# A change to a kernel

A Trainium2 kernel in raw Bass. Each change is traced through the code before it is run; then its result is given, and at the end why.

## The inputs

From the reference program:

~~~python
D_MODEL = 1024
BATCH = 1
SEQ = 256
DEPTH = 2
N_EVEN = (DEPTH + 1) // 2
N_ODD = DEPTH // 2
MEM_LEN = 256
NORM_EPS = 1e-6
MLA_HEADS = 8
MLA_NOPE = 64
MLA_ROPE = 32
MLA_QK = MLA_NOPE + MLA_ROPE
MLA_V = 64
MLA_Q_RANK = 384
MLA_KV_RANK = 256
ROPE_BASE = 10000.0
Q_BLOCK = 128
RW_HEADS = 8
RW_HEAD = 64
RW_DIM = RW_HEADS * RW_HEAD
RW_DECAY_LORA = 64
RW_AAA_LORA = 64
RW_GATE_LORA = 128
RW_LN_EPS = 64e-5
MLA_IN = MLA_Q_RANK + MLA_KV_RANK + MLA_ROPE
RW_IN = 3 * RW_DIM + RW_DECAY_LORA + RW_AAA_LORA + RW_GATE_LORA
EVEN_IN = MLA_IN + RW_IN
EVEN_MIX = MLA_HEADS * MLA_V + RW_DIM
SSM_INNER = 2 * D_MODEL
SSM_HEAD = 64
SSM_HEADS = SSM_INNER // SSM_HEAD
SSM_GROUPS = 4
SSM_STATE = 128
SSM_CONV = 4
SSM_CHUNK = 256
SSM_CONV_DIM = SSM_INNER + 2 * SSM_GROUPS * SSM_STATE
ODD_IN = SSM_INNER + SSM_CONV_DIM + SSM_HEADS
X_HEADS = 4
X_HEAD = 128
X_DIM = X_HEADS * X_HEAD
FFN_HIDDEN = -((-8 * D_MODEL) // (3 * 256)) * 256
EPS = 1e-6
CONV_WIDTH = 4
LRU_BLOCKS = 8
def setup_inputs(seed=0):
    out = dict(first_inputs(seed))
    for name, value in second_inputs(seed + 1).items():
        if name != "x":
            out[name + "_2"] = value
    return out
def setup_inputs(seed=0):
    import zlib
    import numpy as np
    out = dict(_drawn_inputs(seed))
    spreads = {}
    factors = {'mla_q_norm': 3.19,
     'mla_q_hnorm': 3.383,
     'mla_k_hnorm': 4.449,
     'xa_norm_x': 3.919,
     'xa_norm_mem': 2.769,
     'xa_q_hnorm': 3.499,
     'xa_k_hnorm': 3.944,
     'ln_mix_2': 2.69,
     'ln_ffn_2': 2.677,
     'e_lru_b_a_2': 8.0,
     'e_lru_b_i_2': 4.09,
     'e_q_norm_2': 8.0,
     'e_k_norm_2': 8.0,
     'e_sinks_2': 24.368,
     'o_out_norm_2': 21.594}
    for name, (base, spread) in spreads.items():
        noise = np.random.default_rng([zlib.crc32(name.encode()), seed]).standard_normal(out[name].shape)
        drawn = base * np.exp(spread * noise) if base else spread * noise
        out[name] = jnp.asarray(drawn.astype(out[name].dtype))
    for name, factor in factors.items():
        out[name] = (out[name] * factor).astype(out[name].dtype)
    return out
~~~

## The kernel

This version passes the check below. Parts that the changes do not touch are left out, as marked.

~~~python
from contextlib import ExitStack
import numpy as np
import concourse.bass as bass
from concourse import mybir
F32 = mybir.dt.float32
F32R = mybir.dt.float32r
I32 = mybir.dt.int32
U32 = mybir.dt.uint32
ALU = mybir.AluOpType
ACT = mybir.ActivationFunctionType
AX = mybir.AxisListType.X
P = 128
T = 256
TT = T // P
D = 1024
KD = D // P
# ... lines 17 to 21 left out
SLOTS = 4
SLOT = 4096
UNIT = 6144
# ... lines 25 to 28 left out
def shape_constants():
# ... lines 30 to 56 left out
    at, where = 0, {}
    for name, a in parts.items():
        where[name] = (at, a.shape[1])
        at += a.shape[1]
    return np.concatenate([np.asarray(a, np.float32) for a in parts.values()], 1), where
CONSTANTS, CONST_AT = shape_constants()
class Lane:
    def __init__(self, new_semaphore, engine):
        self.new_semaphore, self.engine, self.sem, self.count = new_semaphore, engine, None, 0
    def enter(self, stage):
        self.sem, self.count = self.new_semaphore(f"{stage}_{self.engine}_done"), 0
    def tick(self):
        self.count += 1
        return self.sem, 1
    def at(self):
        return self.sem, self.count
class Bank:
    def __init__(self, ap):
# ... lines 75 to 81 stand in the diff
            return ctx.enter_context(nc.semaphore(name))
        def sb(name, cols, dt=F32):
            return ctx.enter_context(nc.sbuf_tensor(name, [P, cols], dt))
        consts = sb("consts", CONSTANTS.shape[1])
        h_sb = sb("h", TT * D)
        xT_base = nc.sbuf_base
        xT_sb = sb("xT", KD * T)
        memT_sb = sb("memT", KD * T)
        ring_base = nc.sbuf_base
        ring = sb("ring", SLOTS * SLOT)
        ring_low = nc.alloc_sbuf_tensor_at("ring_low", [P, SLOTS * SLOT], F32R, offset=ring_base)
        SMALL = 1560
        small = sb("small_tensors", SMALL)
        small_top = [0]
        ARENA = 27040 - SMALL
        arena_base = nc.sbuf_base
        arena = sb("arena", ARENA)
# ... lines 99 to 103 left out
        x_low = in_three(nc.alloc_sbuf_tensor_at("x_low", [P, KD * T], F32R, offset=arena_base + 4 * (ARENA - KD * T)))
        x_parts = (x_high, x_low)
        PIECES, PIECE = 6, 1024
        piece_ring = nc.alloc_sbuf_tensor_at("pieces_high", [P, PIECES * PIECE], F32R,
                                             offset=arena_base + 4 * (ARENA - KD * T - PIECES * PIECE))
# ... lines 109 to 123 left out
        slots = [Slot(ring[:, s * SLOT:(s + 1) * SLOT], ring_low[:, s * SLOT:(s + 1) * SLOT], new_semaphore(f"ring{s}_landed")) for s in range(SLOTS)]
        slot_turn = [0]
        top = [0]
        def room(cols, dt=F32):
            ap = arena[:, top[0]:top[0] + cols]
            top[0] += cols
            assert top[0] <= ARENA, top[0]
            return ap if dt == F32 else ap.bitcast(dt)
        def split_room(name, cols):
            top[0] = -(-top[0] // 8) * 8
            tensor = nc.alloc_sbuf_tensor_at(name, [P, cols], F32R, offset=arena_base + 4 * top[0])
            top[0] += cols
            assert top[0] <= ARENA, top[0]
# ... lines 137 to 142 left out
        def room3(n, m):
            return room(n * m).rearrange("p (n m) -> p n m", m=m)
        V, S, M, G = (Lane(new_semaphore, n) for n in ("vector", "scalar", "tensor", "gpsimd"))
        block = ctx.enter_context(nc.Block())
        waited = {}
# ... lines 148 to 154 left out
        def enter(stage, keep=0):
            before = [lane.at() for lane in (V, S, M, G) if lane.count]
            for lane in (V, S, M, G):
                lane.enter(stage)
            @block.vector
            def _(dve):
                for due in unseen(dve, before):
                    dve.wait_ge(*due)
            @block.scalar
            def _(act):
                for due in unseen(act, before):
                    act.wait_ge(*due)
            @block.tensor
            def _(pe):
                for due in unseen(pe, before):
                    pe.wait_ge(*due)
            @block.gpsimd
            def _(pool):
                for due in unseen(pool, before):
# ... lines 174 to 181 stand in the diff
                ap = small[:, small_top[0]:small_top[0] + cols]
                small_top[0] += cols
                assert small_top[0] <= SMALL, small_top[0]
# ... lines 185 to 190 stand in the diff
                return dst
            def rows(self, src, n):
                return self.load(self.space(n), src.partition_broadcast(P))
            def cols(self, src, n):
# ... lines 195 to 203 stand in the diff
            @block.sync
            def _(sp):
                for due in unseen(sp, slot.free):
                    sp.wait_ge(*due)
                sp.dma_start(view, src.rearrange("(k p) n -> p k n", p=shape3[0])).then_inc(slot.sem, 16)
            slot.loads += 1
            return slot, view, low, (slot.sem, 16 * slot.loads)
        def transpose_tiles(src, n_k, ready, dst, gain=None, gain_ready=None):
            marks = []
            for k0 in range(0, n_k, 2):
                ks = range(k0, min(k0 + 2, n_k))
                bank = take_bank()
                @block.tensor
                def _(pe):
                    for due in unseen(pe, bank.free, ready):
                        pe.wait_ge(*due)
                    for k in ks:
                        for t in range(TT):
                            at = (k - k0) * T + t * P
                            last = pe.transpose(bank.ap[:, at:at + P], src[:, t, k * P:(k + 1) * P], ident)
                    last.then_inc(*M.tick())
                turned = M.at()
                if gain is None:
                    @block.scalar
                    def _(act):
                        act.wait_ge(*turned)
                        act.copy(dst[:, k0:k0 + len(ks), :],
                                 bank.ap[:, 0:len(ks) * T].rearrange("p (k t) -> p k t", t=T)).then_inc(*S.tick())
                    bank.free = S.at()
                else:
                    @block.vector
                    def _(dve):
# ... lines 236 to 238 left out
                        for k in ks:
                            dve.tensor_scalar(dst[:, k, :], bank.ap[:, (k - k0) * T:(k - k0 + 1) * T],
# ... lines 241 to 243 left out
        def transpose_split(src, n_k, ready, high, low, gain, gain_ready):
            for k0 in range(0, n_k, 2):
# ... lines 246 to 248 left out
                def _(pe):
                    for due in unseen(pe, bank.free, ready):
                        pe.wait_ge(*due)
                    for k in ks:
                        for t in range(TT):
                            at = (k - k0) * T + t * P
                            last = pe.transpose(bank.ap[:, at:at + P], src[:, t, k * P:(k + 1) * P], ident)
# ... lines 256 to 270 left out
                def _(dve):
# ... lines 272 to 274 left out
                    for k in ks:
                        rest = high[:, k, :].bitcast(F32)
                        if gain is None:
                            dve.tensor_tensor(low[:, k, :], part(k), rest, ALU.subtract).then_inc(*V.tick())
                        else:
                            dve.scalar_tensor_tensor(out=low[:, k, :], in0=part(k), scalar=gain[:, k:k + 1], in1=rest,
                                                     op0=ALU.mult, op1=ALU.subtract).then_inc(*V.tick())
# ... lines 282 to 285 left out
            def _(pool):
                for due in unseen(pool, ready):
                    pool.wait_ge(*due)
                pool.tensor_tensor(x, x, const("minus_half")[:, 0:n], ALU.pow).then_inc(*G.tick())
            return G.at()
        def row_rstd(src, n, ready, eps=EPS):
# ... lines 292 to 294 left out
            def _(act):
                for due in unseen(act, ready):
                    act.wait_ge(*due)
                for t in range(TT):
                    for due in unseen(act, S.at() if t else None):
                        act.wait_ge(*due)
                    act.activation(square, src[:, t, :], ACT.Square, accum_out=rstd[:, t:t + 1]).then_inc(*S.tick())
            summed = S.at()
            @block.vector
            def _(dve):
                dve.wait_ge(*summed)
                dve.tensor_scalar(rstd, rstd, 1.0 / n, eps, ALU.mult, ALU.add).then_inc(*V.tick())
            return rstd, reciprocal_root(rstd, TT, V.at())
        def norm_rows(src, n, ready, eps=EPS):
            rstd, have = row_rstd(src, n, ready, eps)
            scaled = room3(TT, n)
            @block.vector
            def _(dve):
                dve.wait_ge(*have)
                for t in range(TT):
                    dve.tensor_scalar(scaled[:, t, :], src[:, t, :], rstd[:, t:t + 1], None,
                                      ALU.mult).then_inc(*V.tick())
            return scaled, V.at()
        def norm_turned(src, n, ready, dst, gain, gain_ready):
            scaled, have = norm_rows(src, n, ready)
            if not isinstance(dst, tuple):
                return transpose_tiles(scaled, n // P, have, dst, gain, gain_ready)
            return transpose_split(scaled, n // P, have, *dst, gain, gain_ready)
        def project(lhs, n_k, w, n_cols, ready, take, first_col=0, rows=P):
            chunk = 512 if n_k <= 8 else 256
            for c0 in range(0, n_cols, chunk):
                n = min(chunk, n_cols - c0)
                slot, view, _, landed = load_weights(w[:, first_col + c0:first_col + c0 + n], (rows, n_k, n))
# ... lines 328 to 340 left out
        def split_piece(view, low_view, shape, landed, after=None):
# ... lines 342 to 346 left out
            def _(act):
                for due in unseen(act, landed, piece_free[at], after):
                    act.wait_ge(*due)
                act.copy(high, view).then_inc(*S.tick())
            rounded = S.at()
            def take_rest():
                if at % 2 or not on_pool[0]:
                    @block.vector
                    def _(dve):
                        dve.wait_ge(*rounded)
                        dve.tensor_tensor(low_view, view, high.bitcast(F32), ALU.subtract).then_inc(*V.tick())
                    return V.at()
                @block.gpsimd
                def _(pool):
                    pool.wait_ge(*rounded)
                    pool.tensor_tensor(low_view, view, high.bitcast(F32), ALU.subtract).then_inc(*G.tick())
# ... lines 363 to 369 left out
        def project_parts(lhs, n_k, w, n_cols, ready, take, first_col=0, after=None, during={}):
            rows = P
# ... lines 372 to 378 left out
            def split_one(i):
# ... lines 380 to 382 left out
                _, view, low, landed = slot_of_chunk[c0]
# ... lines 384 to 386 left out
            for i, (c0, n, k0, k1) in enumerate(pieces):
# ... lines 388 to 390 left out
                slot, _, low, _ = slot_of_chunk[c0]
# ... lines 392 to 408 left out
        def project_few(w, first_col, n, ready, dst):
            slot, view, low, landed = load_weights(w[:, first_col:first_col + n], (P, KD, n))
# ... lines 411 to 424 left out
            def _(act):
                act.wait_ge(*have)
                act.copy(turned_sb[0:n, :], bank.ap[0:n, 0:T]).then_inc(*S.tick())
# ... lines 428 to 439 left out
            def _(dve):
                dve.wait_ge(*have)
                dve.tensor_copy(dst, bank2.ap[:, 0:TT * n].rearrange("p (t n) -> p t n", t=TT)).then_inc(*V.tick())
# ... lines 443 to 445 left out
        def copy_out(dst):
            def take(ps, mark, t, c0, n):
                flip[0] += 1
                if flip[0] % 2:
                    @block.scalar
                    def _(act):
                        act.wait_ge(*mark)
                        act.copy(dst[:, t, c0:c0 + n], ps).then_inc(*S.tick())
                    return S.at()
                @block.vector
                def _(dve):
                    dve.wait_ge(*mark)
                    dve.tensor_copy(dst[:, t, c0:c0 + n], ps).then_inc(*V.tick())
# ... lines 459 to 462 left out
            def _(dve):
                dve.wait_ge(*mark)
                dve.tensor_tensor(h[:, t, c0:c0 + n], h[:, t, c0:c0 + n], ps, ALU.add).then_inc(*V.tick())
# ... lines 466 to 480 left out
        def head_norm(x, n_heads, width, ready, gain, scratch):
            r, have = per_head_rstd(x, n_heads, width, ready, True, EPS, scratch)
            @block.vector
            def _(dve):
                dve.wait_ge(*have)
                dve.tensor_tensor(x, x, r.unsqueeze(2).to_broadcast([P, n_heads, width]), ALU.mult).then_inc(*V.tick())
                dve.wait_ge(*V.at())
                dve.tensor_tensor(x, x, gain.unsqueeze(1).to_broadcast([P, n_heads, width]), ALU.mult).then_inc(*V.tick())
            return V.at()
        def rotate(x1, x2, cos, sin, shape, ready, scratch):
            a1, a2 = scratch
            @block.vector
            def _(dve):
# ... lines 494 to 501 left out
                dve.tensor_tensor(x1, x1, a1, ALU.subtract).then_inc(*V.tick())
                dve.tensor_tensor(x2, x2, a2, ALU.add).then_inc(*V.tick())
            return V.at()
        def attention(q, k, v, heads, d, dv, scale, y, ready, mask=None, causal=False, sink=None):
# ... lines 506 to 523 left out
                def _(act):
                    for due in unseen(act, turned, qk_used.get(i - 2)):
                        act.wait_ge(*due)
                    act.copy(qk[0:d, :], bank.ap[0:d, :]).then_inc(*S.tick())
# ... lines 528 to 596 left out
                def _(act):
                    for due in unseen(act, turned, pt_used.get(i - 2)):
                        act.wait_ge(*due)
                    act.copy(b["pt"], bank.ap).then_inc(*S.tick())
                bank.free = S.at()
                turned_p[i] = S.at()
            def values(i):
# ... lines 604 to 619 left out
                def _(dve):
# ... lines 621 to 623 left out
                    dve.tensor_tensor(y(i), bank.ap[:, 0:TT * dv].rearrange("p (t n) -> p t n", t=TT),
                                      sm["sum"].unsqueeze(2).to_broadcast([P, TT, dv]), ALU.mult).then_inc(*V.tick())
# ... lines 626 to 632 left out
        def invert(groups):
            r4 = lambda ap: ap.rearrange("p (g n) -> p g n", g=4)
            wide = lambda ap: ap.unsqueeze(1).to_broadcast([P, 4, P])
            for g in groups:
                @block.vector
                def _(dve):
                    for due in unseen(dve, g["ready"]):
                        dve.wait_ge(*due)
                    dve.tensor_tensor(r4(g["X"]), r4(g["N"].ap), wide(const("pair")), ALU.mult).then_inc(*V.tick())
                    dve.tensor_tensor(r4(g["XT"]), g["NT"], wide(const("pair_t")), ALU.mult).then_inc(*V.tick())
                    dve.wait_ge(*V.at())
                    dve.tensor_tensor(r4(g["X"]), r4(g["X"]), wide(ident), ALU.add).then_inc(*V.tick())
                    dve.tensor_tensor(r4(g["XT"]), r4(g["XT"]), wide(ident), ALU.add).then_inc(*V.tick())
                g["N"].free = V.at()
                g["have"] = V.at()
            for n, s in enumerate(LEVELS):
                for g in groups:
                    @block.gpsimd
                    def _(pool):
                        for due in unseen(pool, g["ready"], g.get("level_used")):
                            pool.wait_ge(*due)
                        pool.tensor_tensor(r4(g["NL"]), g["NT"], wide(const(f"level{s}")), ALU.mult).then_inc(*G.tick())
# ... lines 655 to 699 left out
        def mla_and_rwkv():
            QR, KVR, RO, NO, HD = 384, 256, 32, 64, 96
            H = 8
            RW = 512
            MI = QR + KVR + RO
            IN = MI + 3 * RW + 256
            par = Params("mix0")
# ... lines 707 to 709 left out
            gh_q = par.rows(a["mla_q_hnorm"][0], HD)
            gh_k = par.rows(a["mla_k_hnorm"][0], HD)
            pos = par.load(par.space(TT, I32), a["positions"][0].rearrange("(t p) -> p t", p=P))
            yield
            enter("mix0")
            proj = room3(TT, IN)
            y = room3(TT, D)
            keep = top[0]
            normed = norm_turned(h, D, None, x_parts, g_in, par.landed())
            load_the_rest()
            project_parts(x_parts, KD, a["ev_w_in"][0], IN, normed, copy_out(proj))
            have = both()
            top[0] = 14200
            memory_once()
            top[0] = keep
# ... lines 725 to 734 left out
            def _(dve):
                dve.wait_ge(*par.landed())
# ... lines 737 to 745 left out
                dve.tensor_scalar(turns, turns, ROUND, None, ALU.subtract).then_inc(*V.tick())
# ... lines 747 to 752 left out
                dve.wait_ge(*V.at())
                dve.tensor_scalar(turns, tables[0], np.pi, -TWO_PI, ALU.is_gt, ALU.mult).then_inc(*V.tick())
                dve.wait_ge(*V.at())
                dve.tensor_tensor(tables[0], tables[0], turns, ALU.add).then_inc(*V.tick())
                dve.wait_ge(*V.at())
                for x, o in ((tables[0], tables[0]), (ang, tables[1])):
                    dve.tensor_scalar(o, x, 3.1415925, -3.1415925, ALU.min, ALU.max).then_inc(*V.tick())
            reduced = V.at()
            @block.scalar
            def _(act):
                act.wait_ge(*reduced)
# ... lines 764 to 769 stand in the diff
            scratch = room(TT * H * HD).rearrange("p (n m) -> p n m", m=HD)
            flat = lambda x: x.rearrange("p t (h n) -> p (t h) n", n=HD)
            n2 = norm_turned(proj[:, :, QR:QR + KVR], KVR, have, ckvT, g_kv, par.landed())
# ... lines 773 to 778 stand in the diff
            @block.gpsimd
            def _(pool):
                for due in unseen(pool, kv_have):
                    pool.wait_ge(*due)
                for t in range(TT):
                    pool.tensor_copy(kh[t][:, :, 0:NO], kvh[t][:, :, 0:NO]).then_inc(*G.tick())
                    pool.tensor_copy(kh[t][:, :, NO:HD], proj[:, t, QR + KVR:MI].unsqueeze(1).to_broadcast([P, H, RO])
                                     ).then_inc(*G.tick())
            k_have = G.at()
            done_k = head_norm(flat(k), TT * H, HD, k_have, gh_k, scratch)
            hs = [room(H * 16).rearrange("p (h n) -> p h n", h=H) for _ in range(2)]
            for xh in (qh, kh):
                for t in range(TT):
# ... lines 792 to 842 stand in the diff
            def _(act):
                for due in unseen(act, shifted):
                    act.wait_ge(*due)
                act.activation(lora[:, :, 0:64], lora[:, :, 0:64], ACT.Tanh).then_inc(*S.tick())
                act.activation(lora[:, :, 128:256], lora[:, :, 128:256], ACT.Sigmoid).then_inc(*S.tick())
            squashed = S.at()
            lT = room(3 * T).rearrange("p (k t) -> p k t", t=T)
            widths = (64, 64, 128)
            for j, w in enumerate(widths):
                bank = take_bank()
                @block.tensor
# ... lines 854 to 862 left out
                def _(dve):
                    for due in unseen(dve, shifted):
# ... lines 865 to 869 left out
            for j, (w, dst, bias) in enumerate(((64, decay, rows["rw_w0"]), (64, lr, rows["rw_a0"]), (128, gate, None))):
                wt = w2a2[j] if j < 2 else g2
                for t in range(TT):
                    bank = take_bank()
                    @block.tensor
                    def _(pe):
# ... lines 876 to 878 left out
                        pe.wait_ge(*par.landed())
# ... lines 880 to 882 left out
                    def _(dve):
                        dve.wait_ge(*have)
                        if bias is not None:
                            dve.tensor_tensor(dst[:, t, :], bank.ap, bias, ALU.add).then_inc(*V.tick())
                        else:
                            dve.tensor_copy(dst[:, t, :], bank.ap).then_inc(*V.tick())
# ... lines 889 to 891 left out
            def _(act):
                act.wait_ge(*have)
                act.activation(decay, decay, ACT.Sigmoid).then_inc(*S.tick())
                act.activation(lr, lr, ACT.Sigmoid).then_inc(*S.tick())
            sig = S.at()
            scratch = room3(TT, RW)
            by_head = lambda x: x.rearrange("p t (h n) -> p (t h) n", n=N)
            both_tiles = lambda x: x.unsqueeze(1).to_broadcast([P, TT, RW])
            norm = room(TT * H)
            @block.vector
            def _(dve):
                dve.wait_ge(*sig)
                dve.tensor_scalar(decay, decay, -float(np.exp(-0.5)), None, ALU.mult).then_inc(*V.tick())
                dve.tensor_tensor(kk, k, both_tiles(rows["rw_k_k"]), ALU.mult).then_inc(*V.tick())
                dve.wait_ge(*V.at())
                dve.tensor_tensor(scratch, kk, kk, ALU.mult).then_inc(*V.tick())
# ... lines 908 to 911 left out
                dve.tensor_scalar(scratch, lr, 1.0, None, ALU.subtract).then_inc(*V.tick())
                dve.wait_ge(*V.at())
                dve.tensor_tensor(scratch, scratch, both_tiles(rows["rw_k_a"]), ALU.mult).then_inc(*V.tick())
# ... lines 915 to 919 left out
            def _(dve):
                dve.wait_ge(*root)
                dve.tensor_tensor(by_head(kk), by_head(kk), norm.unsqueeze(2).to_broadcast([P, TT * H, N]),
                                  ALU.mult).then_inc(*V.tick())
            have_kk = V.at()
            up, down = room3(TT, RW), room3(TT, RW)
            for t in range(TT):
                bank = take_bank()
                @block.tensor
                def _(pe):
                    for due in unseen(pe, bank.free, log_decay):
                        pe.wait_ge(*due)
                    pe.matmul(bank.ap, const("upto_mid"), decay[:, t, :], start=True, stop=True).then_inc(*M.tick())
                have = M.at()
                @block.scalar
                def _(act):
                    act.wait_ge(*have)
                    act.activation(up[:, t, :], bank.ap, ACT.Exp).then_inc(*S.tick())
                    act.activation(down[:, t, :], bank.ap, ACT.Exp, scale=-1.0).then_inc(*S.tick())
                @block.vector
                def _(dve):
# ... lines 941 to 943 left out
                    dve.tensor_tensor(scratch[:, t, :], bank.ap, decay[:, t, :], ALU.subtract).then_inc(*V.tick())
# ... lines 945 to 947 left out
            def _(act):
                act.wait_ge(*excl)
                act.activation(scratch, scratch, ACT.Exp).then_inc(*S.tick())
# ... lines 951 to 964 left out
            def _(act):
                act.wait_ge(*have)
                act.activation(carry[0:N, :], bank.ap[0:N, 0:H], ACT.Exp).then_inc(*S.tick())
# ... lines 968 to 972 left out
            def _(dve):
# ... lines 974 to 977 left out
                dve.tensor_tensor(rk, rk, both_tiles(r_k), ALU.mult).then_inc(*V.tick())
# ... lines 979 to 982 left out
                dve.tensor_tensor(lr, lr, kk, ALU.mult).then_inc(*V.tick())
                dve.wait_ge(*V.at())
                dve.tensor_tensor(lr, lr, down, ALU.mult).then_inc(*V.tick())
# ... lines 986 to 1028 left out
                        def _(act):
                            for due in unseen(act, turned, idle[g], scaled):
                                act.wait_ge(*due)
                            act.copy(tv[0:N, j, :], bank.ap[0:N, :]).then_inc(*S.tick())
# ... lines 1033 to 1082 left out
                    def _(act):
                        act.wait_ge(*have)
                        act.copy(w["rhs"], bank.ap[:, 0:256]).then_inc(*S.tick())
# ... lines 1086 to 1099 left out
                    def _(act):
                        act.wait_ge(*have)
                        act.copy(w["sa"], bank.ap[:, 0:256]).then_inc(*S.tick())
# ... lines 1103 to 1127 left out
                    def _(act):
                        act.wait_ge(*have)
                        act.copy(y[:, t, hv], bank.ap[:, 0:256]).then_inc(*S.tick())
# ... lines 1131 to 1149 left out
            wide = lambda x: x.unsqueeze(2).to_broadcast([P, H, N])
            @block.vector
            def _(dve):
# ... lines 1153 to 1159 left out
                for t in range(TT):
                    dve.tensor_tensor(yh[t], yh[t], wide(sv[:, t, :]), ALU.subtract).then_inc(*V.tick())
# ... lines 1162 to 1170 left out
            def _(dve):
                dve.wait_ge(*root)
                for t in range(TT):
                    dve.tensor_tensor(yh[t], yh[t], wide(sv[:, t, :]), ALU.mult).then_inc(*V.tick())
                    dve.tensor_tensor(sh[t], vh[t], wide(bv[:, t, :]), ALU.mult).then_inc(*V.tick())
                dve.wait_ge(*V.at())
                dve.tensor_tensor(y, y, both_tiles(rows["rw_ln_g"]), ALU.mult).then_inc(*V.tick())
                dve.tensor_tensor(spare, spare, both_tiles(rows["rw_ln_b"]), ALU.add).then_inc(*V.tick())
# ... lines 1179 to 1181 left out
                dve.tensor_tensor(y, y, gate, ALU.mult).then_inc(*V.tick())
        after_take = []
        def project_turned(w, first_col, n_tiles, ready, take):
            behind = []
            for c0 in range(0, n_tiles, 4):
                slot, view, _, landed = load_weights(w[:, first_col + c0 * P:first_col + (c0 + 4) * P], (P, KD, 4 * P))
# ... lines 1188 to 1205 left out
        def project_turned_parts(w, first_col, n_tiles, ready, take):
            behind, split, parts_ready, loaded = [], {}, {}, {}
            def split_one(i):
# ... lines 1209 to 1211 left out
                _, view, low, landed = loaded[c0]
# ... lines 1213 to 1216 left out
            for i in range(n_tiles):
                run_ahead(i, n_tiles, split_one, split, parts_ready)
                slot, _, low, _ = loaded[i // 4 * 4]
# ... lines 1220 to 1238 left out
        def conv_project(w, first_col, n_tiles, taps, bias, params_ready, ready, func, finish, turned_by=project_turned):
# ... lines 1240 to 1242 left out
            def take(i, ps, mark):
# ... lines 1244 to 1259 left out
                def squash(dst, after):
                    @block.scalar
                    def _(act):
# ... lines 1263 to 1265 left out
                        act.activation(dst, raw[b], func).then_inc(*S.tick())
# ... lines 1267 to 1273 left out
        def softplus(x, scratch, ready):
# ... lines 1275 to 1284 left out
            def _(act):
                act.wait_ge(*have)
                act.activation(e, e, ACT.Exp, scale=-1.0).then_inc(*S.tick())
            have = S.at()
            @block.vector
            def _(dve):
                dve.wait_ge(*have)
                dve.tensor_scalar(w, e, 1.0, None, ALU.add).then_inc(*V.tick())
            have = V.at()
            @block.scalar
            def _(act):
                act.wait_ge(*have)
                act.activation(lw, w, ACT.Ln).then_inc(*S.tick())
            have = S.at()
            @block.vector
            def _(dve):
                dve.wait_ge(*have)
                dve.tensor_scalar(w, w, 1.0, None, ALU.subtract).then_inc(*V.tick())
# ... lines 1303 to 1315 left out
        def mamba():
            INNER, NH, HDM, GR, NS = 2048, 32, 64, 4, 128
# ... lines 1318 to 1337 left out
            BT = room(GR * T).rearrange("p (g t) -> p g t", t=T)
            CT = room(GR * T).rearrange("p (g t) -> p g t", t=T)
            z = room3(TT, INNER)
            def finish(i, squash, done, free, keep_mark):
                if i >= 16:
                    dst = (BT if i < 20 else CT)[:, (i - 16) % 4, :]
# ... lines 1344 to 1357 left out
                    def _(act):
                        act.wait_ge(*turned)
                        act.copy(x[:, :, i * P:(i + 1) * P], bank.ap[:, 0:T].rearrange("p (t n) -> p t n", t=TT)).then_inc(*S.tick())
# ... lines 1361 to 1368 left out
            wide = lambda r: r.unsqueeze(1).to_broadcast([P, TT, NH])
            made = {}
            def step_sizes():
                @block.vector
                def _(dve):
                    for due in unseen(dve, dt_have):
                        dve.wait_ge(*due)
                    dve.tensor_tensor(dt, dt, wide(dtb), ALU.add).then_inc(*V.tick())
                @block.scalar
                def _(act):
                    act.activation(alog, alog, ACT.Exp).then_inc(*S.tick())
# ... lines 1380 to 1416 left out
            def _(act):
                for due in unseen(act, z_have):
                    act.wait_ge(*due)
                act.activation(z, z, ACT.Silu).then_inc(*S.tick())
# ... lines 1421 to 1432 left out
                def _(act):
                    act.wait_ge(*have)
                    act.copy(cb[g], bank.ap[:, 0:384]).then_inc(*S.tick())
# ... lines 1436 to 1441 left out
            def decays(i):
# ... lines 1443 to 1452 left out
                def _(dve):
# ... lines 1454 to 1456 left out
                    dve.scalar_tensor_tensor(out=seg[b][:, 0:P], in0=bank.ap[:, 0:P], scalar=cum["ap"][:, 0, i:i + 1],
                                             in1=const("after_neg"), op0=ALU.subtract, op1=ALU.add).then_inc(*V.tick())
                    dve.tensor_scalar(seg[b][:, P:T], bank.ap[:, P:T], cum["ap"][:, 0, i:i + 1], None,
                                      ALU.subtract).then_inc(*V.tick())
                    dve.scalar_tensor_tensor(out=seg[b][:, T:T + P], in0=bank.ap[:, P:T],
                                             scalar=cum["ap"][:, 1, i:i + 1], in1=const("after_neg"),
                                             op0=ALU.subtract, op1=ALU.add).then_inc(*V.tick())
# ... lines 1464 to 1466 left out
                def _(act):
                    act.wait_ge(*have)
                    act.activation(seg[b], seg[b], ACT.Exp).then_inc(*S.tick())
# ... lines 1470 to 1527 left out
            def _(dve):
                dve.wait_ge(*summed)
                dve.tensor_scalar(r, r, 1.0 / 512, EPS, ALU.mult, ALU.add).then_inc(*V.tick())
            root = reciprocal_root(r, TT * GR, V.at())
            @block.vector
            def _(dve):
                dve.wait_ge(*root)
                dve.tensor_tensor(y8, y8, r.unsqueeze(2).to_broadcast([P, TT * GR, 512]), ALU.mult).then_inc(*V.tick())
# ... lines 1536 to 1553 left out
            def _(dve):
                dve.wait_ge(*have)
                dve.tensor_copy(cum, bank.ap[:, 0:2 * n].rearrange("p (t n) -> p t n", t=TT)).then_inc(*V.tick())
# ... lines 1557 to 1569 left out
            def _(dve):
                dve.wait_ge(*have)
                dve.tensor_copy(cumT[0:n, :], bank.ap[0:n, 0:T]).then_inc(*V.tick())
            bank.free = V.at()
            return {"ap": cumT, "ready": V.at()}, {"ap": cum, "ready": copied}
        def cross(layer):
# ... lines 1576 to 1589 left out
            def _(dve):
                dve.wait_ge(*par.landed())
                for k in range(KD):
                    dve.tensor_scalar(mT[:, k, :], memT[:, k, :], g_m[:, k:k + 1], None, ALU.mult).then_inc(*V.tick())
# ... lines 1594 to 1617 left out
            def _(dve):
                dve.wait_ge(*have)
                for t in range(TT):
                    dve.tensor_scalar(mem[:, t, :], mem[:, t, :], rstd[:, t:t + 1], None, ALU.mult).then_inc(*V.tick())
            return transpose_tiles(mem, KD, V.at(), memT)
        def swiglu(stage, gain, src, n_pairs):
# ... lines 1624 to 1636 left out
            up_landed = [new_semaphore(f"{stage}_up{b}_landed") for b in range(2)]
            down_landed = [new_semaphore(f"{stage}_down{b}_landed") for b in range(2)]
            up_done, silu_done, product_done, hh_done, hl_done, down_done = (
                new_semaphore(f"{stage}_{n}_done") for n in ("up", "silu", "product", "hidden_high", "hidden_low", "down"))
            up_high, up_low, down_high, down_low = (
                new_semaphore(f"{stage}_{n}_done") for n in ("up_high", "up_low", "down_high", "down_low"))
            units = [ring[:, b * UNIT:(b + 1) * UNIT] for b in range(2)]
            low = [ring_low[:, b * UNIT:(b + 1) * UNIT] for b in range(2)]
# ... lines 1645 to 1658 left out
            def _(sp):
                for due in unseen(sp, ring_before):
                    sp.wait_ge(*due)
                def up_columns(i, b):
                    c = i * (4 * P) + b * (2 * P)
                    if not (isinstance(i, int) and i == 0):
                        sp.wait_ge(up_done, i * 4 + (2 * b - 2))
                    sp.dma_start(wg[b], src("gate", c).rearrange("(k p) n -> p k n", p=P)).then_inc(up_landed[b], 16)
                    sp.dma_start(wu[b], src("up", c).rearrange("(k p) n -> p k n", p=P)).then_inc(up_landed[b], 16)
                def body(i, first, count):
                    for b in range(count // 2):
# ... lines 1670 to 1672 left out
                        if not first:
                            sp.wait_ge(down_done, i * 4 + (2 * b - 2))
                        sp.dma_start(wd[b], src("down", c).rearrange("(k p) n -> p k n", p=P)).then_inc(down_landed[b], 16)
# ... lines 1676 to 1678 left out
            def _(pe):
# ... lines 1680 to 1695 left out
                def down(i, j, start=False, stop=False):
# ... lines 1697 to 1700 left out
                    for t in range(TT):
                        for n in range(2):
                            rows, cols = slice(t * P, (t + 1) * P), slice(n * 512, (n + 1) * 512)
# ... lines 1704 to 1743 left out
            def _(dve):
                def up_parts(i, b):
                    for n in range(2):
                        c = slice(n * 2048, (n + 1) * 2048)
                        dve.wait_ge(up_high, i * 4 + (2 * b + n + 1))
                        dve.tensor_tensor(low[b][:, c], units[b][:, c], high[b][:, c].bitcast(F32),
                                          ALU.subtract).then_inc(up_low, 1)
                def body(i, first, count):
                    if first:
                        up_parts(0, 0)
                    for j in range(count):
# ... lines 1755 to 1764 left out
                        dve.tensor_tensor(hl[j], hid[j], hh[j].bitcast(F32), ALU.subtract).then_inc(hl_done, 1)
                        if j % 2 == 1:
                            dve.wait_ge(down_high, i * 2 + (b + 1))
                            dve.tensor_tensor(low[b][:, 4096:6144], units[b][:, 4096:6144],
                                              high[b][:, 4096:6144].bitcast(F32), ALU.subtract).then_inc(down_low, 1)
# ... lines 1770 to 1779 left out
        def experts_by_tile():
            E, FE, C = 8, 3584, 512
            NC = FE // C
            MAX_TILES = TT * 2 + E - 1
            TILES = MAX_TILES + 1
# ... lines 1785 to 1797 left out
            rows = room3(TT, D)
# ... lines 1799 to 1801 left out
            def _(dve):
                dve.wait_ge(*have)
                for t in range(TT):
                    dve.tensor_scalar(rows[:, t, :], h[:, t, :], rstd[:, t:t + 1], None, ALU.mult).then_inc(*V.tick())
            normed = transpose_tiles(rows, KD, V.at(), xT, g_col, par.landed())
            @block.vector
            def _(dve):
                dve.wait_ge(*normed)
                dve.wait_ge(*par_row.landed())
                dve.tensor_tensor(rows, rows, g_row.unsqueeze(1).to_broadcast([P, TT, D]), ALU.mult).then_inc(*V.tick())
# ... lines 1812 to 1828 left out
            def _(dve):
# ... lines 1830 to 1837 left out
                dve.tensor_tensor(w2, best[:, :, 1], best[:, :, 0], ALU.subtract).then_inc(*V.tick())
# ... lines 1839 to 1841 left out
            def _(act):
                act.wait_ge(*have)
                act.activation(w2, w2, ACT.Exp).then_inc(*S.tick())
# ... lines 1845 to 1879 left out
            off, low = (room(TILES * E).rearrange("p (n e) -> p n e", e=E) for _ in range(2))
# ... lines 1881 to 1947 left out
            SLOTS_HERE = 7
# ... lines 1949 to 1953 left out
            landed = [new_semaphore(f"moe_raw{s}_landed") for s in range(SLOTS_HERE)]
# ... lines 1955 to 1966 left out
            def _(sp):
                for due in unseen(sp, ring_before, before_moe):
                    sp.wait_ge(*due)
                def body(i, first):
                    e = sp.value_load(expert_row[0:1, bass.ds(i, 1)], min_val=0, max_val=E - 1)
                    for u in range(HALVES):
# ... lines 1973 to 1977 left out
                        if p == D_:
                            src = w[bass.ds(e * FE + (c * C + part * C // 2), C // 2), :]
                            width = D
                        else:
                            src = w[bass.ds(e * D + part * D // 2, D // 2), c * C:(c + 1) * C]
# ... lines 1983 to 2159 left out
        def lru_and_window():
# ... lines 2161 to 2178 left out
            def _(dve):
                dve.memset(blocks_a, 0.0).then_inc(*V.tick())
                dve.memset(blocks_i, 0.0).then_inc(*V.tick())
            zeroed = V.at()
            @block.gpsimd
            def _(pool):
                pool.wait_ge(*zeroed)
# ... lines 2186 to 2192 left out
            def _(dve):
                dve.wait_ge(*par.landed())
                dve.tensor_scalar(lam, lam, -1.0, None, ALU.mult).then_inc(*V.tick())
# ... lines 2196 to 2198 left out
            gate = room3(NT4, T)
            qkv = room3(TT, (H + 2 * KVH) * N)
            y = room3(TT, H * N)
            keep = top[0]
# ... lines 2203 to 2221 left out
                def _(act):
                    act.wait_ge(*mark)
                    act.activation(gate[:, i, :], ps, ACT.Gelu_apprx_tanh).then_inc(*S.tick())
# ... lines 2225 to 2276 left out
            def _(act):
                act.wait_ge(*have)
                act.activation(root, root, ACT.Sqrt).then_inc(*S.tick())
# ... lines 2280 to 2297 left out
        def deltanet():
# ... lines 2299 to 2314 left out
            keep = top[0]
# ... lines 2316 to 2330 left out
                    def _(act):
                        act.wait_ge(*turned)
                        act.copy(qkv[:, :, i * P:(i + 1) * P], bank.ap[:, 0:T].rearrange("p (t n) -> p t n", t=TT)).then_inc(*S.tick())
# ... lines 2334 to 2342 left out
            wide = lambda r: r.unsqueeze(1).to_broadcast([P, TT, H])
# ... lines 2344 to 2346 left out
                def _(dve):
                    for due in unseen(dve, small_have):
                        dve.wait_ge(*due)
                    dve.tensor_tensor(ld, gab[:, :, W:W + H], wide(dtb), ALU.add).then_inc(*V.tick())
# ... lines 2351 to 2369 left out
                def _(act):
                    act.wait_ge(*mark)
                    act.activation(gab[:, t, c0:c0 + n], ps, ACT.Silu).then_inc(*S.tick())
                return S.at()
            scratch = room3(TT, W)
            def norm_of(j, t):
                def write():
# ... lines 2377 to 2416 left out
            def _(act):
                act.wait_ge(*have)
                act.activation(grow, cum, ACT.Exp).then_inc(*S.tick())
                act.activation(to_end, to_end, ACT.Exp).then_inc(*S.tick())
# ... lines 2421 to 2434 left out
            def _(dve):
                dve.wait_ge(*have)
                dve.tensor_copy(cumT[0:H, :], bank.ap[0:H, 0:T]).then_inc(*V.tick())
                dve.tensor_copy(betaT[0:H, :], bank.ap[0:H, T:2 * T]).then_inc(*V.tick())
# ... lines 2439 to 2486 left out
                    def _(act):
                        act.wait_ge(*have)
                        act.activation(w["DT"], w["DT"], ACT.Exp).then_inc(*S.tick())
# ... lines 2490 to 2580 left out
                    def _(act):
                        for due in unseen(act, have, idle[g]):
                            act.wait_ge(*due)
                        act.copy(w["new"], bank.ap).then_inc(*S.tick())
# ... lines 2585 to 2628 left out
            def _(dve):
                for due in unseen(dve, V.at(), gate_have):
                    dve.wait_ge(*due)
                dve.tensor_tensor(y, y, gab[:, :, 0:W], ALU.mult).then_inc(*V.tick())
# ... lines 2633 to 2639 left out
        def _(sp):
            sp.dma_start(consts[:], a["constants"]).then_inc(const_sem, 16)
            sp.dma_start(h, a["x"][0].rearrange("(t p) d -> p t d", p=P)).then_inc(x_sem, 16)
        @block.vector
        def _(dve):
            dve.wait_ge(const_sem, 16)
            dve.wait_ge(x_sem, 16)
        @block.scalar
        def _(act):
            act.wait_ge(const_sem, 16)
            act.wait_ge(x_sem, 16)
        @block.tensor
        def _(pe):
            pe.wait_ge(const_sem, 16)
            pe.wait_ge(x_sem, 16)
        @block.gpsimd
        def _(pool):
            pool.wait_ge(const_sem, 16)
            pool.wait_ge(x_sem, 16)
        F = 2816
        def ffn_src(layer):
            w13, w2 = a["ffn_w13"][layer], a["ffn_w2"][layer]
            def src(which, c):
# ... lines 2663 to 2715 left out
~~~

## The check

Each version is built for the chip and then run in the instruction-level simulator with its race detector on. The run must end, and the outputs must be finite and agree with the reference within bounds. A version can fail by a data race, a semaphore race, a deadlock, NaN or inf, wrong values, a read of memory that it has not written, or a refusal by the build. The simulator fills memory that was never written with NaN and refuses most reads of bytes that still belong to an earlier tile.

## Change 1, to the kernel above

~~~diff
--- before.py
+++ after.py
@@ -75,7 +75,7 @@
         self.ap, self.free = ap, None
 class Slot:
     def __init__(self, ap, low, sem):
-        self.ap, self.low, self.sem, self.loads, self.free = ap, low, sem, 0, None
+        self.ap, self.low, self.sem, self.loads, self.free, self.lent = ap, low, sem, 0, None, False
 def build(nc, a, out, stages=None):
     with ExitStack() as ctx:
         def new_semaphore(name):
@@ -174,8 +174,9 @@
                     pool.wait_ge(*due)
             top[0] = keep
         class Params:
-            def __init__(self, stage, local=False):
+            def __init__(self, stage, local=False, by_sync=False):
                 self.sem, self.loads, self.local = new_semaphore(f"{stage}_params_landed"), 0, local
+                self.by_sync = by_sync
             def space(self, cols, dt=F32):
                 if self.local:
                     return room(cols, dt)
@@ -185,6 +186,11 @@
                 return ap if dt == F32 else ap.bitcast(dt)
             def load(self, dst, src):
                 self.loads += 1
+                if self.by_sync:
+                    @block.sync
+                    def _(sp):
+                        sp.dma_start(dst, src, allow_slow_non_contiguous=True).then_inc(self.sem, 16)
+                    return dst
                 @block.gpsimd
                 def _(pool):
                     pool.dma_start(dst, src, allow_slow_non_contiguous=True).then_inc(self.sem, 16)
@@ -195,9 +201,13 @@
                 return self.load(self.space(n // P), src.rearrange("(k p) -> p k", p=P))
             def landed(self):
                 return self.sem, 16 * self.loads
+        def take_slot():
+            while slots[slot_turn[0] % SLOTS].lent:
+                slot_turn[0] += 1
+            slot_turn[0] += 1
+            return slots[(slot_turn[0] - 1) % SLOTS]
         def load_weights(src, shape3):
-            slot = slots[slot_turn[0] % SLOTS]
-            slot_turn[0] += 1
+            slot = take_slot()
             n = shape3[1] * shape3[2]
             view = slot.ap[0:shape3[0], 0:n].rearrange("p (k n) -> p k n", n=shape3[2])
             low = slot.low[0:shape3[0], 0:n].rearrange("p (k n) -> p k n", n=shape3[2])
@@ -764,6 +774,10 @@
                 for x in tables:
                     act.activation(x, x, ACT.Sin).then_inc(*S.tick())
             rope_ready = S.at()
+            before_norms = top[0]
+            loaded, mu, mu_slot = rwkv_load(have)
+            write_shift = rwkv_shift(proj[:, :, MI:IN], have, loaded[0], mu, mu_slot)
+            top[0] = before_norms
             n1 = norm_turned(proj[:, :, 0:QR], QR, have, cqT, g_q, par.landed())
             project(cqT, 3, a["mla_w_uq"][0], H * HD, n1, copy_out(q))
             q_have = both()
@@ -773,6 +787,7 @@
             done_q = head_norm(flat(q), TT * H, HD, q_have, gh_q, scratch)
             project(ckvT, 2, a["mla_w_ukv"][0], H * 128, n2, copy_out(kv))
             kv_have = both()
+            write_shift()
             kvh = [kv[:, t, :].rearrange("p (h n) -> p h n", h=H) for t in range(TT)]
             qh = [q[:, t, :].rearrange("p (h n) -> p h n", h=H) for t in range(TT)]
             kh = [k[:, t, :].rearrange("p (h n) -> p h n", h=H) for t in range(TT)]
@@ -792,51 +807,73 @@
                     cos, sin = (x[:, t, :].unsqueeze(1).to_broadcast([P, H, 16]) for x in tables)
                     rotated = rotate(xh[t][:, :, NO:NO + 16], xh[t][:, :, NO + 16:HD], cos, sin, None,
                                      [done_q, done_k, rope_ready, V.at()], hs)
+            top[0] = before_norms
             attention(lambda t, i: qh[t][:, i, :], lambda t, i: kh[t][:, i, :], lambda t, i: kvh[t][:, i, NO:128],
                       H, HD, 64, HD ** -0.5, lambda i: y[:, :, i * 64:(i + 1) * 64], rotated,
                       mask=const("causal"), causal=True)
-            rwkv(proj[:, :, MI:IN], y[:, :, RW:2 * RW], keep)
+            rwkv(proj[:, :, MI:IN], y[:, :, RW:2 * RW], keep, loaded)
             y_have = both()
             turned = transpose_split(y, KD, y_have, *x_parts, None, None)
             project_parts(x_parts, KD, a["ev_w_out"][0], D, turned, add_to_h, after=y_have)
-        def rwkv(p, y, keep):
-            RW, H, N = 512, 8, 64
-            enter("rwkv", keep)
-            par = Params("rwkv", local=True)
+        def rwkv_load(have):
+            RW = 512
+            par = Params("rwkv", local=True, by_sync=True)
+            slot = take_slot()
+            slot.lent = True
+            @block.sync
+            def _(sp):
+                for due in unseen(sp, have, slot.free):
+                    sp.wait_ge(*due)
+            mu = par.load(slot.ap[:, 0:3 * RW + 256], a["rw_mu"][0].partition_broadcast(P))
+            top[0] = ARENA - 3 * RW - 7 * RW
+            w2a2 = [par.load(room(RW)[0:64, :], a[n][0]) for n in ("rw_w2", "rw_a2")]
+            g2 = par.load(room(RW), a["rw_g2"][0])
             names = ("rw_w0", "rw_a0", "rw_k_k", "rw_k_a", "rw_ln_g", "rw_ln_b")
             dead_rows = arena[:, top[0]:top[0] + 4 * RW]
             rows = {n: par.rows(a[n][0], RW) for n in names}
             r_k = par.rows(a["rw_r_k"][0].rearrange("h n -> (h n)"), RW)
-            decay, lr, gate, kk = (room3(TT, RW) for _ in range(4))
-            base = top[0]
-            w2a2 = [par.load(room(RW)[0:64, :], a[n][0]) for n in ("rw_w2", "rw_a2")]
-            g2 = par.load(room(RW), a["rw_g2"][0])
-            mark0 = top[0]
-            mu = par.rows(a["rw_mu"][0], 3 * RW + 256)
-            prev = room3(TT, 3 * RW + 256)
+            return (par, rows, r_k, w2a2, g2, dead_rows), mu, slot
+        def rwkv_shift(p, have, par, mu, mu_slot):
+            slot = take_slot()
+            slot.lent = True
+            wide = p.shape[2]
+            prev = slot.ap[:, 0:TT * wide].rearrange("p (t n) -> p t n", t=TT)
             shift_sem = new_semaphore("rwkv_shift_landed")
             @block.vector
             def _(dve):
+                for due in unseen(dve, slot.free):
+                    dve.wait_ge(*due)
                 dve.memset(prev[0:1, 0, :], 0.0).then_inc(*V.tick())
             zeroed = V.at()
             @block.scalar
             def _(act):
+                for due in unseen(act, have, slot.free):
+                    act.wait_ge(*due)
                 act.dma_start(prev[1:P, 0, :], p[0:P - 1, 0, :]).then_inc(shift_sem, 16)
                 act.dma_start(prev[1:P, 1, :], p[0:P - 1, 1, :]).then_inc(shift_sem, 16)
                 act.dma_start(prev[0:1, 1, :], p[P - 1:P, 0, :]).then_inc(shift_sem, 16)
-            @block.vector
-            def _(dve):
-                for due in unseen(dve, (shift_sem, 48)):
-                    dve.wait_ge(*due)
-                dve.wait_ge(*par.landed())
-                dve.wait_ge(*zeroed)
-                dve.tensor_tensor(prev, prev, p, ALU.subtract).then_inc(*V.tick())
-                dve.wait_ge(*V.at())
-                dve.tensor_tensor(prev, prev, mu.unsqueeze(1).to_broadcast([P, TT, 3 * RW + 256]), ALU.mult).then_inc(*V.tick())
-                dve.wait_ge(*V.at())
-                dve.tensor_tensor(p, p, prev, ALU.add).then_inc(*V.tick())
-            shifted = V.at()
-            top[0] = mark0
+            def write():
+                @block.vector
+                def _(dve):
+                    for due in unseen(dve, (shift_sem, 48)):
+                        dve.wait_ge(*due)
+                    dve.wait_ge(*par.landed())
+                    dve.wait_ge(*zeroed)
+                    dve.tensor_tensor(prev, prev, p, ALU.subtract).then_inc(*V.tick())
+                    dve.wait_ge(*V.at())
+                    dve.tensor_tensor(prev, prev, mu.unsqueeze(1).to_broadcast([P, TT, wide]), ALU.mult).then_inc(*V.tick())
+                    dve.wait_ge(*V.at())
+                    dve.tensor_tensor(p, p, prev, ALU.add).then_inc(*V.tick())
+                slot.free = mu_slot.free = V.at()
+                slot.lent = mu_slot.lent = False
+            return write
+        def rwkv(p, y, keep, loaded):
+            RW, H, N = 512, 8, 64
+            enter("rwkv", keep)
+            par, rows, r_k, w2a2, g2, dead_rows = loaded
+            shifted = None
+            decay, lr, gate, kk = (room3(TT, RW) for _ in range(4))
+            base = top[0]
             r, k, v = (p[:, :, i * RW:(i + 1) * RW] for i in range(3))
             lora = p[:, :, 3 * RW:]
             @block.scalar
~~~

### Trace

1. Hunks in order.
- `Slot` gains `lent`.
- `Params` gains `by_sync`, and `load` then issues from the sync queue on the same semaphore.
- `take_slot` skips lent slots, and `load_weights` calls it.
- In `mla_and_rwkv`, `rwkv_load` and `rwkv_shift` run before the norms, then `top[0]` returns to `before_norms`.
- `write_shift()` follows `kv_have`.
- Attention starts at `before_norms`.
- `rwkv` receives `loaded`. `mu` and `prev` move into ring slots, the other parameters move to the arena top, and `shifted` becomes None.

2. Slot arithmetic. `mu` needs 3*512+256 = 1792 columns and `prev` needs 2*1792 = 3584, both under SLOT = 4096. With two of four slots lent, the `mla_w_uq` projection (768 columns, chunk 512) makes two loads and `mla_w_ukv` (1024 columns) makes two, all on the two free slots. The `while` in `take_slot` stops because at most two are lent. `write` then runs `slot.lent = mu_slot.lent = False`, so later projections have four slots again.

3. Can the new writers of those slots hit weights still being read? For `mu`, sync runs `for due in unseen(sp, have, slot.free)` ahead of the DMA on the same queue. For `prev`, vector waits `slot.free` before the memset, and scalar waits `have, slot.free` before its three DMAs. `have = both()` follows the input projection, whose copies out of PSUM come after the matmuls that read the slots. The rounding copy and the low subtraction precede those matmuls. The ring is ordered.

4. Within `prev`: the memset writes partition 0 of tile 0. The DMAs write partitions 1..127 of tile 0, partitions 1..127 of tile 1 and partition 0 of tile 1. These are disjoint and cover 128 by 2. `write` waits `(shift_sem, 48)`, which is three full increments of 16. The Trainium skill's DMA page says only the full count means that all the data has landed, and 48 is the total for all three, so one DMA's early increments cannot meet it. `zeroed` is waited too.

5. Parameter semaphore. The loads are `mu`, two of `w2a2`, `g2`, six rows and `r_k`, eleven in all. `par.landed()` is formed after all of them, so it is 176, again the total. Vector waits it in `write`, and the PE waits it in the printed `pe.wait_ge(*par.landed())`. The bias rows are read later by vector, which has already waited.

6. Arena placement. ARENA = 27040-1560 = 25480. `top[0] = ARENA - 3 * RW - 7 * RW` = 20360. Eleven loads less `mu` take 10*512 = 5120 columns, ending at 25480 exactly; the assert allows equality. `x_low` starts at 25480-2048 = 23432 and the pieces at 17288, so the loads land on memory of the input projection. Is that still being read? Sync waits `have` first, and each piece and `x_low` is read by matmuls (and by the low subtraction ahead of them) before the final copies. That wait closes it. `memory_once` begins at 14200; its printed parts are a 2048-column row buffer and the norm's scratch, far below 20360.

7. Does anything between touch 20360 and up before rwkv reads it? proj takes 2*2464 = 4928 and y 2048, so `keep` is 6976 if the arena begins at zero. q, k, kv, cqT and ckvT add 1536+1536+2048+768+512 = 6400, so `before_norms` is about 13500 with the tables. The norms, `scratch` of 1536 and `hs` of 256 stay several thousand columns below 20360. Attention now starts at about 13500 instead of above them. Its sizes are left out, but it starts lower than in the passing version. `project` uses ring slots only; `project_parts` does not run until after `y_have`.

8. Attention now overlays the norm buffers, `scratch` and `hs`. Who still reads them? The scaled rows are read by transposes that feed cqT and ckvT, then the projections, then `q_have` and `kv_have`, then `head_norm`, then `rotate`. The k side goes through pool's copies and `k_have`. Attention's ready mark is `rotated`, a vector mark after all of these. The printed `act.copy(qk...)` waits `turned`, which follows the PE's use of that ready mark. q, k, kv and tables are allocated before `before_norms`, since the diff shows no allocation of them after it. The overlay is ordered as far as the lines are printed.

9. `write` updates `p`, columns MI:IN of proj. Other readers in the window are q and kv norms on 0:640 and pool's copy of QR+KVR:MI, which are disjoint columns. The shift DMAs that read `p` have finished at 48. Between the three dependent vector instructions there is `dve.wait_ge(*V.at())` each time, so the same-engine read after write has its wait, which the Trainium skill's VectorE page requires.

10. `shifted = None`: who orders scalar's Tanh on `lora` after vector's write? `enter("rwkv", keep)` takes `before` from every lane, and scalar waits the final vector count of mix0, later than `write`. Vector, PE and pool wait likewise. `unseen` accepts None, as `norm_turned(h, D, None, ...)` shows for a ready mark. No wait is lost.

11. Space in rwkv. The block `decay, lr, gate, kk` now begins at 6976 and `base` is 11072; formerly seven rows of 512 lay below, so every later allocation drops by at least 3584. The old version fitted 25480, so the new top is at most 21896. That is exactly where `rows` begin, after `w2a2` and `g2` at 20360..21896. Only those two could be overlaid, and only by a late peak; they are dead after the lora matmuls, which formerly also lay at `base`. `dead_rows` still starts at the first of the six rows, in the same order. Whether a left-out line names `mark0` cannot be seen.

12. Queue order. Sync waits `have`, which of sync's own work depends only on loads issued earlier; later loads for uq and ukv come behind it. Scalar's wait needs only PE and vector work already ahead. No cycle appears. `write` waits sync and scalar DMAs already issued, while `write_shift()` precedes every vector instruction of the k path; nothing ahead depends on it.

13. Operands and names. `loaded` packs six items and `rwkv` unpacks six in the same order. `p.shape[2]` is 1792. Sync and scalar both issue plain same-dtype copies, which the DMA page allows on the hardware path. `mu` broadcasts over two tiles on the same partitions as `prev`.

14. Weighing. No fault was followed to a failure. The riskiest new access is the early parameter DMA over `x_low` and the pieces at 20360..25480, closed by `unseen(sp, have, slot.free)`; the overlay by attention is closed by `rotated`. Remaining doubt lies in left-out rwkv and attention allocations. The forecast is a pass.

Verdict before the run: it passes the check (chance of passing: 80 in 100).

### Result

The version passed the check.

## Why change 1 passed

A near version failed with a data race:

~~~text
RaceCondition: Single-core race (core 0)
WRITE(ring) without proper synchronization with prior op WRITE(ring) that updates rwkv_params_landed to 16, but this WRITE only waited on rwkv_params_landed >= 0. Both are SDMA packets (numbered per (queue, engine) ring, over the whole run, in the order their producers registered them): prior is packets on HWDGE queue of SP (qSPDynamicHW) engines 0,1,2,3,4,5,6,7,8,9,10,11,12,13,14,15 (#7 on engine 0); current is packets on HWDGE queue of SP (qSPDynamicHW) engines 0,1,2,3,4,5,6,7,8,9,10,11,12,13,14,15 (#20 on engine 0): same ring (engine 0), but no packet from #7 up to (not including) #20 carri [cut]
[cut]
~~~

From that version to this one:

~~~diff
--- before.py
+++ after.py
@@ -76,5 +76,5 @@
 class Slot:
     def __init__(self, ap, low, sem):
-        self.ap, self.low, self.sem, self.loads, self.free = ap, low, sem, 0, None
+        self.ap, self.low, self.sem, self.loads, self.free, self.lent = ap, low, sem, 0, None, False
 def build(nc, a, out, stages=None):
     with ExitStack() as ctx:
@@ -202,7 +202,11 @@
             def landed(self):
                 return self.sem, 16 * self.loads
+        def take_slot():
+            while slots[slot_turn[0] % SLOTS].lent:
+                slot_turn[0] += 1
+            slot_turn[0] += 1
+            return slots[(slot_turn[0] - 1) % SLOTS]
         def load_weights(src, shape3):
-            slot = slots[slot_turn[0] % SLOTS]
-            slot_turn[0] += 1
+            slot = take_slot()
             n = shape3[1] * shape3[2]
             view = slot.ap[0:shape3[0], 0:n].rearrange("p (k n) -> p k n", n=shape3[2])
@@ -815,6 +819,6 @@
             RW = 512
             par = Params("rwkv", local=True, by_sync=True)
-            slot = slots[slot_turn[0] % SLOTS]
-            slot_turn[0] += 1
+            slot = take_slot()
+            slot.lent = True
             @block.sync
             def _(sp):
@@ -831,6 +835,6 @@
             return (par, rows, r_k, w2a2, g2, dead_rows), mu, slot
         def rwkv_shift(p, have, par, mu, mu_slot):
-            slot = slots[slot_turn[0] % SLOTS]
-            slot_turn[0] += 1
+            slot = take_slot()
+            slot.lent = True
             wide = p.shape[2]
             prev = slot.ap[:, 0:TT * wide].rearrange("p (t n) -> p t n", t=TT)
@@ -862,4 +866,5 @@
                     dve.tensor_tensor(p, p, prev, ALU.add).then_inc(*V.tick())
                 slot.free = mu_slot.free = V.at()
+                slot.lent = mu_slot.lent = False
             return write
         def rwkv(p, y, keep, loaded):
~~~

The easiest place to break was the ring between `rwkv_load` and `write_shift()`. `mu` sits in one slot and `prev` in the next. Before `write` reads them, `mla_w_uq` makes two loads (768 columns in chunks of 512) and `mla_w_ukv` makes two (1024 columns).

The near version took slots by plain rotation over `SLOTS = 4`. Counting from `mu`'s slot as 0, `prev` is 1, the `mla_w_uq` loads take 2 and 3, and the first `mla_w_ukv` load returns to slot 0, with the second due on slot 1. `slot.free` still held an older mark there, so sync did not wait for `mu`.

The message fits. The prior write of `ring` raises `rwkv_params_landed` to 16, which is `mu`, the first of eleven parameter loads. The later SP write waited only for `>= 0`. That it is the first `mla_w_ukv` load is likely; its name is cut off.

Here `slot.lent = True` with `while slots[slot_turn[0] % SLOTS].lent` keeps all four loads on slots 2 and 3. After `write`, `slot.free = mu_slot.free = V.at()` makes the next load wait for the last vector step.

The rule comes from the message, and the DMA page agrees: two DMA writes on one queue are not ordered by it, so a completion wait or disjoint bytes is needed.

The trace in hindsight. Step 2 decided it: two lent slots, four loads "all on the two free slots". It did not say that plain rotation would bring the third of those loads back to `mu`, and step 14 ranked the arena load as riskiest instead. Step 3 closed taking the slots but not giving them back; `slot.free = mu_slot.free = V.at()` does that.

The sums hold: 11 loads make 176, and 20360 + 5120 = 25480.

Steps 7, 8 and 11 rested on allocations left out, and step 3 on left-out lines that set `slot.free`. The pass settles these doubts for the simulator; a run on a chip is not run.

To carry over. When a change keeps data in a slot of a rotating ring, count the loads issued before its last reader, and check that rotation skips the slot or that its free mark already covers that reader.
